# A change to a kernel

A Trainium2 kernel in raw Bass. Each change is traced through the code before it is run; then its result is given, and at the end why.

## The inputs

From the reference program:

~~~python
D_MODEL = 1024
BATCH = 1
SEQ = 256
DEPTH = 2
HEAD_DIM = 64
ROT_DIM = HEAD_DIM // 4
ROPE_THETA = 500000.0
NORM_EPS = 1e-6
Q_BLOCK = 128
D_FF = 2816
NEG_INF = -1e30
A_GROUPS = 4
A_CHUNK = 128
A_WIDTH = A_GROUPS * HEAD_DIM
B_HEADS = 12
B_KV_HEADS = 3
B_WIDTH = B_HEADS * HEAD_DIM
B_KV_WIDTH = B_KV_HEADS * HEAD_DIM
CMP_LEN = 32
CMP_STRIDE = 16
CMP_HIDDEN = 256
SLC_BLOCK = 64
SLC_TOPN = 8
WINDOW = 512
N_BRANCH = 3
FORCE_SCORE = 1e4
C_HEADS = 8
C_WIDTH = C_HEADS * HEAD_DIM
IDX_HEADS = 4
IDX_DIM = 32
IDX_ROT = IDX_DIM // 4
DSA_TOPK = 256
D_HEADS = 8
D_WIDTH = D_HEADS * HEAD_DIM
MOBA_BLOCK = 256
MOBA_TOPK = 3
EVEN_SPLITS = (2 * A_WIDTH, B_WIDTH) + (B_KV_WIDTH,) * 6 + (B_HEADS * N_BRANCH,)
ODD_SPLITS = (C_WIDTH, HEAD_DIM, HEAD_DIM, IDX_HEADS * IDX_DIM, IDX_DIM, IDX_HEADS, D_WIDTH, D_WIDTH, D_WIDTH)
EVEN_IN = sum(EVEN_SPLITS)
ODD_IN = sum(ODD_SPLITS)
MIX_OUT = A_WIDTH + B_WIDTH
N_EVEN = (DEPTH + 1) // 2
N_ODD = DEPTH // 2
RWKV_HEADS = 8
def setup_inputs(seed=0):
    out = dict(first_inputs(seed))
    for name, value in second_inputs(seed + 1).items():
        if name != "x":
            out[name + "_2"] = value
    return out
def setup_inputs(seed=0):
    import zlib
    import numpy as np
    out = dict(_drawn_inputs(seed))
    spreads = {}
    factors = {'rwkv_ln_g_2': 4.416,
     'rwkv_ln_b_2': 2.934,
     'vres_b_2': 81.53,
     'mla_q_norm_g_2': 8.0,
     'mla_kv_norm_g_2': 5.687,
     'mla_qk_norm_q_2': 8.0,
     'mla_qk_norm_k_2': 8.0,
     'gdn_norm_g_2': 3.225,
     'vres_mu_2': 8.0,
     'vres_down_2': 4.417,
     'vres_up_2': 4.374,
     'ple_norm_g_2': 2.668}
    for name, (base, spread) in spreads.items():
        noise = np.random.default_rng([zlib.crc32(name.encode()), seed]).standard_normal(out[name].shape)
        drawn = base * np.exp(spread * noise) if base else spread * noise
        out[name] = jnp.asarray(drawn.astype(out[name].dtype))
    for name, factor in factors.items():
        out[name] = (out[name] * factor).astype(out[name].dtype)
    return out
~~~

## The kernel

This version passes the check below. Parts that the changes do not touch are left out, as marked.

~~~python
from collections import namedtuple
from contextlib import ExitStack
import numpy as np
import concourse.bass as bass
from concourse import mybir
F32 = mybir.dt.float32
BF16 = mybir.dt.bfloat16
I32 = mybir.dt.int32
U32 = mybir.dt.uint32
ALU = mybir.AluOpType
ACT = mybir.ActivationFunctionType
AX = mybir.AxisListType.X
P = 128
S = 256
TB = S // P
D = 1024
KT = D // P
HD = 64
BANK = 512
GROUP = 256
A_WIDTH = 256
SEVEN_SPARE = 3 * 4 * BANK + 4 * BANK
UNIT = KT * GROUP
RING = 9 * UNIT
# ... lines 25 to 29 left out
FF_PAIRS = 11
def constant_table():
    r = np.arange(P)
    row, col = r[:, None], r[None, :]
# ... lines 34 to 63 left out
    where, at = {}, 0
# ... lines 65 to 68 left out
    return np.ascontiguousarray(np.concatenate(list(parts.values()), axis=1)), where
# ... lines 70 to 86 left out
    where, at = {}, 0
# ... lines 88 to 90 left out
    return np.ascontiguousarray(np.concatenate([np.asarray(a) for a in parts.values()], axis=1)), where
# ... lines 92 to 97 left out
    where, at = {}, 0
# ... lines 99 to 101 left out
    return np.ascontiguousarray(np.concatenate([np.asarray(a).ravel() for a in parts.values()])[None]), where
# ... lines 103 to 106 left out
    out, at = [], 0
# ... lines 108 to 119 left out
EVEN_CHUNKS = [512] * 4 + [420]
ODD_CHUNKS = [292] + [512] * 4
# ... lines 122 to 124 left out
RWKV_IN, MLA_IN, GDN_QKV = 1792, 416, 1536
def even_columns():
# ... lines 127 to 133 stand in the diff
def odd_columns():
    qc, kc, vc, qi, ki, wi, qd, kd, vd = (np.arange(n) + at for at, n in zip(
        (0, 512, 576, 640, 768, 800, 804, 1316, 1828), (512, 64, 64, 128, 32, 4, 512, 512, 512)))
    return np.concatenate([qi, ki, wi, kc, vc, qd, kd, qc, vd])
def merge_chunks(w_gate, branches, w_out):
    gates = [(0, 256), (D, 256), (256, 256), (D + 256, 256), (2 * D, 512), (512, 256), (768, 256), (D + 512, 512), (2 * D + 512, 512)]
# ... lines 140 to 142 left out
    return np.concatenate([np.ascontiguousarray(w).ravel() for w in out])
NE, QUAD, BLOCK, ROUNDS, GROUPS = 8, 4, 32, 3, 14
# ... lines 145 to 158 left out
    for at, (group, kind, i) in enumerate(mixture_units()):
# ... lines 160 to 170 left out
        for half in range(2):
# ... lines 172 to 216 left out
class Program:
    def __init__(self, nc, inp, tables):
# ... lines 219 to 222 left out
        self.before = None
        sb = lambda name, n: self.ctx.enter_context(nc.sbuf_tensor(name, [P, n], F32))
        self.ring = sb("ring", RING)
# ... lines 226 to 232 left out
        self.mean, self.rstd, self.warm = stats[:, 4:6], stats[:, 6:8], stats[:, 8:9]
# ... lines 234 to 240 left out
        self.psum = self.ctx.enter_context(nc.psum_tensor("psum", [P, 8, BANK], F32))
        self.x = self.x_sb[:].rearrange("p (b d) -> p b d", b=TB)
        self.xT = self.xT_sb[:].rearrange("p (k t) -> p k t", k=KT)
# ... lines 244 to 249 left out
        at, n = self.const_at[name]
        return self.consts[:, at:at + n]
    def col(self, name):
        at, n = self.col_at[name]
        return self.cols[:, at:at + n]
# ... lines 255 to 261 left out
        at, n = self.row_at[name]
# ... lines 263 to 268 left out
    def solo(self, engine, steps, loads=()):
# ... lines 270 to 276 left out
    def __init__(self, prog):
        self.prog = prog
# ... lines 279 to 287 left out
        self.block = self.block_ctx.__enter__()
        return self
    def semaphore(self, name):
        s = self.ctx.enter_context(self.prog.nc.semaphore(f"{name}_{self.number}"))
        self.sems.append(s)
        return s
# ... lines 294 to 297 left out
        self.prog.before = self
class Steps:
    def __init__(self, eng, sem):
        self.eng, self.sem, self.n = eng, sem, 0
# ... lines 302 to 306 left out
class Arena:
    def __init__(self, prog, at=0):
        self.prog, self.at = prog, at
    def take(self, *shape, align=1):
        n = int(np.prod(shape))
        assert self.at + n <= self.prog.arena_size, ("arena", self.at, n, self.prog.arena_size)
        v = self.prog.arena[:, self.at:self.at + n]
        self.at += n
        if len(shape) == 1:
            return v
        names = "abcd"[:len(shape)]
        kw = {names[i]: shape[i] for i in range(len(shape) - 1)}
        return v.rearrange(f"p ({' '.join(names)}) -> p {' '.join(names)}", **kw)
# ... lines 320 to 322 left out
    def __init__(self, prog, pieces):
        self.prog, self.pieces = prog, pieces
        self.arrived = {}
    def buffer(self, i):
        src, at = self.pieces[i]
        return self.prog.ring[:, at:at + src.shape[1]] if isinstance(at, int) else at
# ... lines 329 to 337 left out
    def wait(self, eng, i):
        eng.wait_ge(*self.arrived[i])
    def missing(self):
        return [i for i in range(len(self.pieces)) if i not in self.arrived]
def chunk_weights(prog, flat, widths, places, kt=KT):
    pieces, at = [], 0
# ... lines 344 to 347 left out
FFN_LAYOUTS = {
# ... lines 349 to 353 left out
    slots, sums = FFN_LAYOUTS[layout]
# ... lines 355 to 359 left out
    w.slots, w.sums, w.down = slots, sums, total + 1
    return w
def transposes(prog, sources, dst, width=P, gains=None):
    n = len(sources)
    banks = [(b, min(4, n - 4 * b)) for b in range(-(-n // 4))]
    with prog.phase() as ph:
        bank_full, emptied = ph.semaphore("bank_full"), [ph.semaphore("emptied_by_scalar"), ph.semaphore("emptied_by_vector")]
# ... lines 367 to 395 left out
    def __init__(self, prog, ph, xn, gain, scaled=True, rows=None, rstd=None):
        self.prog, self.xn, self.gain, self.scaled = prog, xn, gain, scaled
        self.rows, self.rstd = (prog.x, prog.rstd) if rows is None else (rows, rstd)
        self.piece_scaled, self.turned = ph.semaphore("piece_scaled"), ph.semaphore("turned")
        self.turned_by = [ph.semaphore("xT_by_scalar"), ph.semaphore("xT_by_vector")]
    def on_tensor(self, pe):
        prog = self.prog
        src = self.xn if self.scaled else prog.x
        for j in range(4):
            for b in range(TB):
                if self.scaled:
                    pe.wait_ge(self.piece_scaled, TB * j + b + 1)
                for i in range(2):
                    k = 2 * j + i
                    last = pe.transpose(prog.psum[:, 4 + j, i * S + b * P:i * S + (b + 1) * P],
                                        src[:, b, k * P:(k + 1) * P], prog.ident)
            last.then_inc(self.turned, 1)
# ... lines 413 to 416 left out
        prog = self.prog
# ... lines 418 to 431 left out
        prog = self.prog
# ... lines 433 to 439 left out
    def __init__(self, prog, ph, junk, order=None):
        self.prog, self.junk = prog, junk
        self.order = order or [(b, n) for b in range(TB) for n in range(2)]
        self.added, self.squared = ph.semaphore("added"), ph.semaphore("squared")
        self.mean_ready, self.rooted, self.rstd_ready = (ph.semaphore(n) for n in ("mean_ready", "rooted", "rstd_ready"))
    def on_scalar(self, act):
        prog = self.prog
# ... lines 447 to 456 left out
        prog = self.prog
# ... lines 458 to 463 left out
    def __init__(self, prog, ph, junk, order, gain, rows):
        self.prog, self.junk, self.order, self.gain, self.rows = prog, junk, order, gain, rows
        self.added, self.squared = ph.semaphore("added"), ph.semaphore("squared")
        self.gained, self.gained_squared = ph.semaphore("gained"), ph.semaphore("gained_squared")
        self.means_ready, self.rooted, self.rstds_ready = (ph.semaphore(n) for n in ("means_ready", "rooted", "rstds_ready"))
    def on_scalar(self, act):
        prog = self.prog
# ... lines 471 to 490 left out
        prog = self.prog
        first, both = prog.two_means[:, 0:2], prog.two_means[:, 2:4]
# ... lines 493 to 506 left out
        last = pe.transpose(prog.psum[:, bank, k * P:(k + 1) * P], prog.x[:, b, n * BANK + k * P:n * BANK + (k + 1) * P], prog.ident)
# ... lines 508 to 513 left out
    def __init__(self, prog, ph, junk, gain, banks, norm=True):
        self.prog, self.junk, self.gain, self.banks, self.norm = prog, junk, gain, banks, norm
        self.added, self.squared = ph.semaphore("added"), ph.semaphore("squared")
        self.turned, self.copied = ph.semaphore("first_rows_turned"), ph.semaphore("first_rows_copied")
    def on_tensor(self, pe, i):
        pe.wait_ge(self.added, i + 1)
        turn_block(self.prog, pe, FIRST_ROWS[i], self.banks[i]).then_inc(self.turned, 1)
    def on_scalar(self, act):
        prog = self.prog
# ... lines 523 to 534 left out
    def __init__(self, prog, ph, junk, gain, banks, blocks=LAST_ROWS, norm=True):
        self.prog, self.junk, self.gain, self.banks, self.blocks, self.norm = prog, junk, gain, banks, blocks, norm
        self.turned, self.copied = ph.semaphore("rows_turned"), ph.semaphore("rows_copied")
        self.squared, self.mean_ready, self.rooted, self.ready = (
            ph.semaphore(n) for n in ("entry_squared", "entry_mean_ready", "entry_rooted", "entry_rstd_ready"))
    def on_tensor(self, pe):
        for block, bank in zip(self.blocks, self.banks):
            turn_block(self.prog, pe, block, bank).then_inc(self.turned, 1)
    def wait_block(self, pe, block):
        if block in self.blocks:
            pe.wait_ge(self.copied, self.blocks.index(block) + 1)
    def on_vector(self, dve):
        for i, ((b, n), bank) in enumerate(zip(self.blocks, self.banks)):
# ... lines 548 to 554 left out
        for i, block in enumerate(self.blocks):
# ... lines 556 to 561 left out
        prog = self.prog
# ... lines 563 to 567 left out
def stay_busy(prog, pe, bank, n):
    zeros = prog.const("zero").bitcast(BF16)[:, 0:P]
    for _ in range(n):
        pe.matmul(prog.psum[:, bank, :], zeros, spread(zeros.unsqueeze(1), 4, P), start=True, stop=True)
PRODUCTS = ("P1", "P6", "P5", "P7", "P2", "P4", "P3")
FIRST_PRODUCTS = ("P1", "P2", "P5", "P6", "P7", "P4", "P3")
# ... lines 574 to 580 left out
def feed_forward(prog, weights, gain, factor=1.0, after=(), side=None, loads=None, meanwhile=None, fresh=False, exit_gain=None, then="rows", last_norm=None):
    total, psum, ring = FF_PAIRS, prog.psum, prog.ring
    mem = Arena(prog)
    base = mem.take(4096)
    entry_junk = base[:, 0:2 * BANK].rearrange("p (i n) -> p i n", i=2)
# ... lines 586 to 590 left out
    u2, v, first_gate, gate1, p1 = (mem.take(GROUP) for _ in range(5))
# ... lines 592 to 597 left out
        at = weights.slots[c % 3]
# ... lines 599 to 611 left out
        blocks = {"11": hT[:, g, 0, :], "12": hT[:, g, 1, :], "21": hT[:, g, 2, :], "22": hT[:, g, 3, :]}
# ... lines 613 to 617 left out
    made_at = lambda c, name: 7 * c + order_of(c).index(name) + 1
    posted_at = lambda c, name: 7 * c + POSTED[name]
    with prog.phase() as ph:
        made, turned, acc_made, pair_used = (ph.semaphore(n) for n in ("made", "blocks_turned", "acc_made", "pair_used"))
        x_mixed_done, summed, posted, first_posted = (
            ph.semaphore(n) for n in ("x_mixed", "weights_summed", "posted", "first_gate"))
        mixed, down_summed, settled = (ph.semaphore(n) for n in ("hidden_mixed", "down_summed", "settled"))
        silu_ready, copied, p1_copied = (ph.semaphore(n) for n in ("silu_ready", "hidden_copied", "p1_copied"))
        entry = Entry(prog, ph, entry_junk, gain, (6, 7, 3, 4), FIRST_ROWS + LAST_ROWS if fresh else LAST_ROWS)
# ... lines 627 to 804 left out
            def sums_behind(c, i):
                if c < total - 1:
                    sum_up(c + 1, i)
                else:
                    sum_down(0, i)
# ... lines 810 to 842 left out
                dve.tensor_tensor(u2, p1, bank("P6"), ALU.add).then_inc(posted, 1)
# ... lines 844 to 846 left out
                dve.tensor_tensor(v, bank("P7"), u2, ALU.add).then_inc(posted, 1)
                dve.wait_ge(posted, posted_at(c, "v"))
                dve.tensor_tensor(up[:, 1, :], bank("P5"), v, ALU.add).then_inc(posted, 1)
            def finish(c):
                dve.wait_ge(made, made_at(c, "P4"))
                dve.tensor_tensor(gate1, v, bank("P4"), ALU.subtract).then_inc(posted, 1)
# ... lines 853 to 942 left out
BLOCK_PRODUCTS = ("P1", "P2", "P5", "P6", "P3", "P7", "P4")
BLOCK_FACTORS = {"P1": ("11", "11"), "P2": ("12", "21"), "P3": ("S4", "22"), "P4": ("22", "T4"),
                 "P5": ("S1", "T1"), "P6": ("S2", "T2"), "P7": ("S3", "T3")}
class SevenProducts:
    def __init__(self, prog, ph, weights, lhsT, banks, mem, order=BLOCK_PRODUCTS):
        self.prog, self.weights, self.banks, self.order = prog, weights, banks, order
        low, high, half = slice(0, KT // 2), slice(KT // 2, KT), KT // 2
# ... lines 950 to 956 left out
        self.mixed, self.summed, self.made = (ph.semaphore(n) for n in ("rows_mixed", "weights_summed", "blocks_made"))
    def bank(self, name):
        return self.prog.psum[:, self.banks[name], :]
    def wait_made(self, eng, name):
        eng.wait_ge(self.made, self.order.index(name) + 1)
    def mix_on_vector(self, dve, i):
        out, a, b, op = (("S1", "21", "22", ALU.add), ("S2", "S1", "11", ALU.subtract),
                         ("S4", "12", "S2", ALU.subtract), ("S3", "11", "21", ALU.subtract))[i]
        if i in (1, 2):
            dve.wait_ge(self.mixed, i)
        dve.tensor_tensor(self.a[out], self.a[a], self.a[b], op).then_inc(self.mixed, 1)
    def sum_on_vector(self, dve, i):
        out, a, b = (("T1", "12", "11"), ("T2", "22", "T1"), ("T3", "22", "12"), ("T4", "T2", "21"))[i]
        if i == 0:
            self.weights.wait(dve, 0)
            self.weights.wait(dve, 1)
        elif i in (1, 3):
            dve.wait_ge(self.summed, i)
        dve.tensor_tensor(self.w[out], self.w[a], self.w[b], ALU.subtract).then_inc(self.summed, 1)
    def on_tensor(self, pe, name, wait_rows=None, fresh=True):
        left, right = BLOCK_FACTORS[name]
        if left[0] == "S":
            pe.wait_ge(self.mixed, {"S1": 1, "S2": 2, "S4": 3, "S3": 4}[left])
        if right[0] == "T":
            pe.wait_ge(self.summed, int(right[1]))
        else:
            self.weights.wait(pe, int(right[1]) - 1)
        for k in range(KT // 2):
            if wait_rows:
                wait_rows(k)
# ... lines 987 to 992 stand in the diff
        p1_copied, settled = ph.semaphore("p1_copied"), ph.semaphore("settled")
        seven = SevenProducts(prog, ph, weights, lhsT, {"P1": 0, "P2": 1, "P5": 2, "P6": 3, "P3": 4, "P7": 6, "P4": 7}, spare)
        tail = Exit(prog, ph, junk, gain, (5, 0))
        @ph.block.tensor
        def _(pe):
            for name in BLOCK_PRODUCTS:
                seven.on_tensor(pe, name)
                if name == "P6":
                    tail.on_tensor(pe, 0)
                elif name == "P7":
                    pe.wait_ge(p1_copied, 1)
                    tail.on_tensor(pe, 1)
        @ph.block.scalar
        def _(act):
            seven.wait_made(act, "P1")
            act.activation(p1, seven.bank("P1"), ACT.Copy).then_inc(p1_copied, 1)
            tail.on_scalar(act)
        @ph.block.vector
        def _(dve):
# ... lines 1012 to 1022 left out
            dve.wait_ge(p1_copied, 1)
            add(0, 0, p1).then_inc(settled, 1)
            seven.wait_made(dve, "P2")
            dve.wait_ge(settled, 1)
            add(0, 0, seven.bank("P2")).then_inc(tail.added, 1)
            seven.wait_made(dve, "P5")
            add(0, 1, seven.bank("P5")).then_inc(settled, 1)
            add(1, 1, seven.bank("P5")).then_inc(settled, 1)
# ... lines 1031 to 1046 left out
class Group:
    def __init__(self, jobs, places, opens, hide=None, mask=None, gate=None, out=()):
        self.jobs, self.places, self.opens, self.hide, self.mask, self.gate, self.out = jobs, places, opens, hide, mask, gate, out
        self.half = len(jobs[0])
        self.count = 2 * self.half
        self.n = jobs[0][0][1].shape[1]
        self.keys, self.blocks = min(self.n, P), -(-self.n // P)
        self.banks = {bank for bank, at in places}
class OutputTurn:
    def __init__(self, source, dst):
        self.source, self.dst = source, dst
def attention(prog, groups, mem, plain=None):
# ... lines 1059 to 1061 left out
    least, sums = mem.take(4, 16), mem.take(4, 16)
# ... lines 1063 to 1072 left out
    with prog.phase() as ph:
# ... lines 1074 to 1077 left out
        plain_turned, plain_copied = ph.semaphore("plain_turned"), ph.semaphore("plain_copied")
        @ph.block.tensor
        def _(pe):
            def score(i, g):
# ... lines 1082 to 1087 left out
                for j in range(g.half):
                    for x in range(2):
                        qT, kT, _ = g.jobs[x][j]
                        last = pe.matmul(psum[:, 2 * (i % 2) + x, j * g.n:(j + 1) * g.n], qT, kT, start=g.mask is None, stop=True,
                                         skip_group_check=g.mask is not None)
# ... lines 1093 to 1225 left out
def causal_groups(prog, heads, mask, out):
    groups = []
    pairs = len(heads[0])
# ... lines 1229 to 1237 left out
class RopeTables:
    def __init__(self, prog):
        self.prog = prog
        n1, n2 = prog.const_at["freq"][1], prog.const_at["freq2"][1]
        self.n1, self.n = n1, n1 + n2
        prog.cos = prog.rope[:, 0:TB * self.n].rearrange("p (b f) -> p b f", b=TB)
        prog.sin = prog.rope[:, TB * self.n:2 * TB * self.n].rearrange("p (b f) -> p b f", b=TB)
# ... lines 1245 to 1247 left out
    def begin(self, ph):
        self.step, self.wrapped_angles, self.tables = ph.semaphore("rope_step"), ph.semaphore("wrapped_angles"), ph.semaphore("rope_tables")
# ... lines 1250 to 1288 left out
def rotate_to(do, prog, v, to, first, half, work, done, count):
# ... lines 1290 to 1302 left out
def heads_of(z, at, n, width=HD):
    return z[:, :, at:at + n * width].rearrange("p b (h d) -> p b h d", h=n)
def twice(do, dst, src):
    do(do.eng.tensor_copy(dst[:, :, :, 0, :], src), do.eng.tensor_copy(dst[:, :, :, 1, :], src))
def even_mixer(prog, w_in, w_out, w_next, exit_gain):
    NH, NG = 12, 3
    PAIRS6 = NH // 2
    NC = 15
    KC, VC, Q5, A, KS, Q0, VS, VW, GL = 0, 256, 512, 640, 1152, 1536, 2176, 2368, 2560
    KPOS, FIRST = 1152, 6
    mem = Arena(prog)
# ... lines 1314 to 1316 left out
    rot = mem.take(TB, 18 * HD)
    work = mem.take(2 * TB * 8 * 8)
# ... lines 1319 to 1345 stand in the diff
        padded, summed, sums_copied, sums_turned, hid, made, copied = (
            ph.semaphore(n) for n in ("padded", "summed", "sums_copied", "sums_turned", "hidden_done", "made", "copied"))
# ... lines 1348 to 1384 stand in the diff
                    for b in range(TB):
                        last = pe.transpose(psum[:, bank, i * S + b * P:i * S + (b + 1) * P], source(b), prog.ident)
                last.then_inc(turned, 1)
            def turn_sums():
                pe.wait_ge(sums_copied, 1)
                for t in range(2):
                    last = pe.transpose(psum[:, 5, t * P:(t + 1) * P], sums[:, t * P:(t + 1) * P], prog.ident)
                last.then_inc(sums_turned, 1)
            entry.on_tensor(pe)
# ... lines 1394 to 1401 stand in the diff
            chunk(2)
            prog.wait_load(pe, "cmp_w1", "cmp_w2")
# ... lines 1404 to 1410 left out
            last.then_inc(summed, 1)
# ... lines 1412 to 1415 left out
            last.then_inc(made, 1)
# ... lines 1417 to 1420 left out
            last.then_inc(made, 1)
            pe.wait_ge(masked, 1)
            pe.wait_ge(scaled, TB)
            for b in range(TB):
# ... lines 1425 to 1427 left out
                last.then_inc(mixed, 1)
            pe.wait_ge(rotated, 2)
            pe.wait_ge(unturned, 2)
            for i in range(2):
                pe.wait_ge(copied, i + 1)
                turn(4 + i, [lambda b, t=t: rot[:, b, 3 * i * HD + t * HD:3 * i * HD + t * HD + P] for t in range(2)])
            for i, p in enumerate((5, 0)):
                pe.wait_ge(gated_out, 4 * (i + 1))
                turn(6 + i, (lambda b: raw_pair(b, p), lambda b: rot_pair(b, p)))
# ... lines 1437 to 1448 stand in the diff
            if f < 5:
                return kT[:, 2 * (f - 3):2 * (f - 3) + 2, :].rearrange("p i t -> p (i t)")
            return qT[:, (5, 0, 1, 2, 3, 4)[f - 5]].rearrange("p i t -> p (i t)")
        fill_bank = lambda f: 4 + f if f < 3 else 4 + (f - 3) % 4
        @ph.block.scalar
        def _(act):
            def fill(f):
# ... lines 1456 to 1495 stand in the diff
        def gather(eng, x, done):
            name = ("cmp_pos_k", "cmp_pos_v")[x]
            n = 0
            for par in range(2):
                half = slice(par * HD, (par + 1) * HD)
                for first, count, g in ((0, 3, 0),) if par == 0 else ((0, 2, 1), (2, 1, 0)):
                    t = kcvcT[half, 3 * x + first:3 * x + first + count, :].rearrange("p g (n m) -> p g n m", m=16)
# ... lines 1503 to 1512 left out
        def _(dve):
            do = Steps(dve, step)
            def fill(f):
                dve.wait_ge(turned, f + 1)
                if f >= 5:
# ... lines 1518 to 1557 stand in the diff
            dve.tensor_copy(v_cmp[0:NC], psum[0:NC, 5, 0:NG * HD].rearrange("p (g d) -> p g d", g=NG)).then_inc(copied, 1)
            for b in range(TB):
                dve.wait_ge(mixed, b + 1)
                for g in range(4):
                    c = slice(g * HD, (g + 1) * HD)
                    dve.scalar_tensor_tensor(o[:, b, c], psum[:, 6 + b, c], prog.col("sgu_b")[:, g:g + 1],
# ... lines 1564 to 1571 stand in the diff
            for b in range(TB):
                cg = gates[:, b, :].rearrange("p (h n) -> p h n", n=3)[:, :, 0]
                do(dve.tensor_scalar(cg, cg, prog.const("cmp_any")[:, b:b + 1], None, ALU.mult))
        @ph.block.gpsimd
        def _(pool):
            plain = lambda v, at, n: v[:, :, at:at + n * HD].rearrange("p b (h d) -> p b h d", h=n)[:, :, :, 16:HD]
# ... lines 1578 to 1597 stand in the diff
    groups = []
    turned_o = Arena(prog, max(mem.at, o_end + SEVEN_SPARE))
    oT = turned_o.take(KT, S)
    gate_of = lambda b: gates[:, b, :].rearrange("p (x h n) -> p x n h", x=2, n=3)
    place = lambda p: (6 + p // 4, p % 4 * P)
    for b in range(TB):
        rows, n = slice(b * P, (b + 1) * P), (b + 1) * P
# ... lines 1605 to 1626 left out
def odd_mixer(prog, w_in, w_out, w_next, exit_gain):
    NH, NI, ID, TOP = 8, 4, 32, 64
    QI, KI, WI, KC, VC, QD, KD, QC, VD = (0, 128, 160, 164, 228, 292, 804, 1316, 1828)
# ... lines 1630 to 1632 left out
    work = mem.take(2 * TB * NH * 8)
# ... lines 1634 to 1636 left out
    xn_at = mem.at
# ... lines 1638 to 1642 left out
    xn = Arena(prog, xn_at).take(TB, D)
# ... lines 1644 to 1647 left out
    proj = lambda c, tb: psum[:, (2 * c + tb) % 4, 0:ODD_CHUNKS[c]]
    with prog.phase() as ph:
        bank_full, z_ready, z_vector = ph.semaphore("bank_full"), ph.semaphore("z_by_scalar"), ph.semaphore("z_by_vector")
        rotated, doubled, turned = ph.semaphore("rotated"), ph.semaphore("doubled"), ph.semaphore("tiles_turned")
        turned_by = [ph.semaphore("copied_by_scalar"), ph.semaphore("copied_by_vector")]
        logits, rectified, step = ph.semaphore("logits"), ph.semaphore("rectified"), ph.semaphore("vector_step")
        entry = Entry(prog, ph, xn.rearrange("p b (i n) -> p (b i) n", i=2)[:, 0:2], prog.col("mix_norm1"), (6, 7))
# ... lines 1655 to 3109 left out
    def __init__(self, prog):
        self.prog, self.at = prog, 0
    def take(self, *shape):
        n = int(np.prod(shape))
        assert self.at + n <= RING, ("ring", self.at, n)
        v = self.prog.ring[:, self.at:self.at + n]
        self.at += n
        if len(shape) == 1:
            return v
        names = "abcd"[:len(shape)]
        kw = {names[i]: shape[i] for i in range(len(shape) - 1)}
        return v.rearrange(f"p ({' '.join(names)}) -> p {' '.join(names)}", **kw)
# ... lines 3122 to 3502 left out
    def __init__(self, prog, stream, gain, side):
        self.prog, self.stream, self.gain, self.side = prog, stream, gain, side
        self.mem = Arena(prog)
        self.router = self.mem.take(KT, NE)
# ... lines 3507 to 3509 left out
    def buffer(self, c):
        return self.prog.ring[:, SLOT_AT[2 * c]:SLOT_AT[2 * c] + 2 * UNIT]
    def wait(self, eng, c):
        pass
# ... lines 3514 to 3946 left out
    def __init__(self, prog, layer):
        self.prog, self.layer, self.loaded = prog, layer, False
# ... lines 3949 to 3964 left out
    def on_tensor(self, pe, b, bank):
        if b == 0:
            self.prog.wait_load(pe, f"pT{self.layer}", f"ple_proj{self.layer}")
        else:
            pe.wait_ge(self.taken, 2 * b)
        for n in range(2):
            for i in range(2):
                last = pe.matmul(self.prog.psum[:, bank + n, :], self.pT[:, i, b * P:(b + 1) * P],
                                 self.proj[:, i, n * BANK:(n + 1) * BANK], start=(i == 0), stop=(i == 1))
        last.then_inc(self.made, 1)
# ... lines 3975 to 4186 left out
~~~

## The check

Each version is built for the chip and then run in the instruction-level simulator with its race detector on. The run must end, and the outputs must be finite and agree with the reference within bounds. A version can fail by a data race, a semaphore race, a deadlock, NaN or inf, wrong values, a read of memory that it has not written, or a refusal by the build. The simulator fills memory that was never written with NaN and refuses most reads of bytes that still belong to an earlier tile. The race detector takes semaphore waits and drains, with what follows from them, as order. Queue order serves between TensorE's matmuls and transposes, except in the row-tile case below; on another engine it does not order a compute instruction's write after an earlier compute instruction's read, whatever the distance. It also counts as data races, when nothing orders them, two engines on one PSUM bank and 32-partition quadrant, reads included; two matmuls from different row tiles of one tiling mode into one bank and quadrant; and two Pool instructions in which different Q7 cores both read or both write the same 16 partitions, the cores being counted from each operand's start partition. A wait on an engine's compute instruction covers its earlier compute instructions. Most reads of SBUF or PSUM bytes last written under another tensor's name are refused, padding included.

## Change 1, to the kernel above

~~~diff
--- before.py
+++ after.py
@@ -127,7 +127,7 @@
     a, q, kc, vc, ks, vs, kw, vw, gl = (np.arange(n) + at for at, n in zip(
         (0, 512, 1280, 1472, 1664, 1856, 2048, 2240, 2432), (512, 768, 192, 192, 192, 192, 192, 192, 36)))
     pairs = q.reshape(2, 6, HD).transpose(1, 0, 2).reshape(6, P)
-    return np.concatenate([kc, vc, pairs[5], a, ks, kw, pairs[:5].ravel(), vs, vw, gl])
+    return np.concatenate([kc, pairs[5][:HD], vc, pairs[5][HD:], a, ks, kw, pairs[:5].ravel(), vs, vw, gl])
 def even_rows():
     heads = np.arange(A_WIDTH, D).reshape(2, 6, HD).transpose(1, 0, 2)
     return np.concatenate([np.arange(A_WIDTH), heads.ravel()])
@@ -987,6 +987,124 @@
             last = pe.matmul(self.bank(name), self.a[left][:, k, :], self.w[right][:, k, :], start=(fresh and k == 0), stop=(k == KT // 2 - 1),
                              skip_group_check=not fresh)
         last.then_inc(self.made, 1)
+CHUNK_BANK = {"P1": 0, "P2": 0, "P6": 1, "P5": 2, "P3": 2, "P7": 3, "P4": 1}
+CHUNK_POSTED = (None, "u2", "v", "c22", "c21", "c12")
+class BlockedChunks:
+    def __init__(self, prog, ph, weights, widths, z, bases, sums, mixes, temps):
+        self.prog, self.weights, self.widths, self.z, self.bases, self.sums, self.temps = prog, weights, widths, z, bases, sums, temps
+        low, high = slice(0, KT // 2), slice(KT // 2, KT)
+        self.x = {"11": prog.xT[:, low, 0:P], "12": prog.xT[:, high, 0:P], "21": prog.xT[:, low, P:S], "22": prog.xT[:, high, P:S]}
+        self.x.update({f"S{i + 1}": mixes[:, i] for i in range(4)})
+        self.made, self.mixed, self.summed, self.p1_copied, self.posted, self.settled = (ph.semaphore(n) for n in (
+            "blocks_made", "rows_mixed", "weights_summed", "p1_copied", "blocks_posted", "chunks_settled"))
+    def order(self, c):
+        return PRODUCTS if c else FIRST_PRODUCTS
+    def made_at(self, c, name):
+        return 7 * c + self.order(c).index(name) + 1
+    def posted_at(self, c, name):
+        return 1 if name == "c11" else 5 * c + 1 + CHUNK_POSTED.index(name)
+    def half(self, c):
+        return self.widths[c] // 2
+    def bank(self, c, name):
+        n, h = CHUNK_BANK[name], self.half(c)
+        if c == 0 and name == "P2":
+            n = 4
+        return self.prog.psum[:, n, 0:h]
+    def block(self, c, b, n):
+        at = self.bases[c] + n * self.half(c)
+        return self.z[:, b, at:at + self.half(c)]
+    def factor(self, c, name):
+        h = self.half(c)
+        if name in ("T1", "T2", "T4"):
+            return self.sums[("T1", "T2", "T4").index(name)][:, :, 0:h]
+        w = self.weights.buffer(c).rearrange("p (k n) -> p k n", k=KT)
+        i, j = {"11": (0, 0), "12": (0, 1), "21": (1, 0), "22": (1, 1), "T3": (0, 1)}[name]
+        return w[:, i * KT // 2:(i + 1) * KT // 2, j * h:(j + 1) * h]
+    def on_tensor(self, pe, c, name):
+        left, right = BLOCK_FACTORS[name]
+        if name == "P1":
+            self.weights.wait(pe, c)
+            if c == 1:
+                pe.wait_ge(self.posted, self.posted_at(0, "u2"))
+            if c:
+                pe.wait_ge(self.settled, 4 * (c - 1) + 2)
+        elif name == "P6" and c:
+            pe.wait_ge(self.posted, self.posted_at(c - 1, "c21"))
+        elif name == "P5" and c:
+            pe.wait_ge(self.posted, self.posted_at(c - 1, "c12"))
+        elif name == "P7" and c:
+            pe.wait_ge(self.posted, self.posted_at(c - 1, "v"))
+        elif name == "P4":
+            pe.wait_ge(self.posted, self.posted_at(c, "u2"))
+        elif name == "P2" and c:
+            pe.wait_ge(self.p1_copied, c + 1)
+        elif name == "P3":
+            pe.wait_ge(self.posted, self.posted_at(c, "c22"))
+        if left[0] == "S":
+            pe.wait_ge(self.mixed, {"S1": 1, "S2": 2, "S3": 3, "S4": 4}[left])
+        if right[0] == "T":
+            pe.wait_ge(self.summed, 4 * c + int(right[1]))
+        fresh = name != "P3" and not (name == "P2" and c)
+        a, w = self.x[left], self.factor(c, right)
+        for k in range(KT // 2):
+            last = pe.matmul(self.bank(c, name), a[:, k, :], w[:, k, :], start=(fresh and k == 0), stop=(k == KT // 2 - 1),
+                             skip_group_check=True)
+        last.then_inc(self.made, 1)
+    def copy_p1(self, act, c):
+        act.wait_ge(self.made, self.made_at(c, "P1"))
+        if c:
+            act.wait_ge(self.posted, self.posted_at(c - 1, "u2"))
+        act.activation(self.temps(c)[0][:, 0:self.half(c)], self.bank(c, "P1"), ACT.Copy).then_inc(self.p1_copied, 1)
+    def settle(self, act, c, name, func=ACT.Copy):
+        b, n = {"c22": (1, 1), "c11": (0, 0), "c21": (1, 0), "c12": (0, 1)}[name]
+        to = of = self.block(c, b, n)
+        if name == "c11" and c:
+            act.wait_ge(self.made, self.made_at(c, "P2"))
+            of = self.bank(c, "P1")
+        else:
+            act.wait_ge(self.posted, self.posted_at(c, name))
+        act.activation(to, of, func, scale=self.prog.rstd[:, b:b + 1]).then_inc(self.settled, 1)
+    def mix_on_vector(self, dve, i):
+        out, a, b, op = (("S1", "21", "22", ALU.add), ("S2", "S1", "11", ALU.subtract),
+                         ("S3", "11", "21", ALU.subtract), ("S4", "12", "S2", ALU.subtract))[i]
+        if i in (1, 3):
+            dve.wait_ge(self.mixed, i)
+        dve.tensor_tensor(self.x[out], self.x[a], self.x[b], op).then_inc(self.mixed, 1)
+    def sum_on_vector(self, dve, c, i):
+        out, a, b = (("T1", "12", "11"), ("T2", "22", "T1"), ("T3", "22", "12"), ("T4", "T2", "21"))[i]
+        if i == 0:
+            self.weights.wait(dve, c)
+        elif i in (1, 3):
+            dve.wait_ge(self.summed, 4 * c + i)
+        if c and i != 2:
+            dve.wait_ge(self.made, self.made_at(c - 1, ("P5", "P6", None, "P4")[i]))
+        dve.tensor_tensor(self.factor(c, out), self.factor(c, a), self.factor(c, b), ALU.subtract).then_inc(self.summed, 1)
+    def post(self, dve, c, name):
+        h = self.half(c)
+        p1, u2, v = (t[:, 0:h] for t in self.temps(c))
+        if name == "u2":
+            dve.wait_ge(self.made, self.made_at(c, "P6"))
+            dve.wait_ge(self.p1_copied, c + 1)
+            last = dve.tensor_tensor(u2, p1, self.bank(c, "P6"), ALU.add)
+        elif name == "v":
+            dve.wait_ge(self.made, self.made_at(c, "P7"))
+            dve.wait_ge(self.posted, self.posted_at(c, "u2"))
+            last = dve.tensor_tensor(v, self.bank(c, "P7"), u2, ALU.add)
+        elif name == "c22":
+            dve.wait_ge(self.made, self.made_at(c, "P5"))
+            dve.wait_ge(self.posted, self.posted_at(c, "v"))
+            last = dve.tensor_tensor(self.block(c, 1, 1), self.bank(c, "P5"), v, ALU.add)
+        elif name == "c11":
+            dve.wait_ge(self.made, self.made_at(c, "P2"))
+            dve.wait_ge(self.p1_copied, 1)
+            last = dve.tensor_tensor(self.block(c, 0, 0), self.bank(c, "P2"), p1, ALU.add)
+        elif name == "c21":
+            dve.wait_ge(self.made, self.made_at(c, "P4"))
+            last = dve.tensor_tensor(self.block(c, 1, 0), v, self.bank(c, "P4"), ALU.subtract)
+        else:
+            dve.wait_ge(self.made, self.made_at(c, "P3"))
+            last = dve.tensor_tensor(self.block(c, 0, 1), u2, self.bank(c, "P3"), ALU.add)
+        last.then_inc(self.posted, 1)
 def add_projection(prog, weights, lhsT, junk, gain, mem, spare):
     p1, u2, v = (mem.take(BANK) for _ in range(3))
     with prog.phase() as ph:
@@ -1319,27 +1437,29 @@
     ssq, scale, gates = mem.take(TB), mem.take(TB), mem.take(TB, 36)
     kcvcT = mem.take(6, S)
     kT = mem.take(4, S)
-    xn_at = mem.at
     qT = mem.take(PAIRS6, 2, S)
     blocks = mem.take(2, 16, HD)
     sums, hidden = mem.take(S), mem.take(2, P)
     k_cmp, v_cmp = mem.take(NG * NC), mem.take(NG, HD)
     squares = mem.take(256)
-    xn = Arena(prog, xn_at).take(TB, D)
+    weight_sums = [prog.ring[:, RING - 2048 + i * 1024:RING - 1024 + i * 1024].rearrange("p (k n) -> p k n", k=KT // 2) for i in range(2)]
+    weight_sums.append(mem.take(KT // 2, GROUP))
     assert mem.at <= prog.arena_size - EVEN_WEIGHTS
+    row_mixes = qT[:, 1:5].rearrange("p i r t -> p i (r t)").rearrange("p i (k t) -> p i k t", k=KT // 2)
+    entry_junk = kcvcT[:, 0:4].rearrange("p (i m) t -> p i (m t)", i=2)
     spare = prog.even_weights
+    first_temps = kT.rearrange("p i t -> p (i t)")[:, 0:3 * GROUP].rearrange("p (i n) -> p i n", i=3)
+    last_temps = spare[:, 0:3 * GROUP].rearrange("p (i n) -> p i n", i=3)
     w1 = spare[:, 0:2 * 16 * 256].rearrange("p (x l h) -> p x l h", x=2, l=16)
     w2k = spare[:, 8192:8448].rearrange("p (t d) -> p t d", t=2)
     w2v = spare[:, 8448:8576].rearrange("p (t d) -> p t d", t=2)
     wT = spare[:, 8576:9088].rearrange("p (g t) -> p g t", g=4)
     sgu_gain = spare[:, 9088:9344]
     psum = prog.psum
-    proj = lambda c, tb: psum[:, (2 * c + tb) % 4, 0:EVEN_CHUNKS[c]]
     raw_pair = lambda b, p: z[:, b, Q5:Q5 + P] if p == 5 else z[:, b, Q0 + p * P:Q0 + (p + 1) * P]
     rot_pair = lambda b, p: rot[:, b, (16 if p == 5 else 6 + 2 * p) * HD:(18 if p == 5 else 8 + 2 * p) * HD]
     with prog.phase() as ph:
-        bank_full, z_scalar, z_vector = ph.semaphore("bank_full"), ph.semaphore("z_by_scalar"), ph.semaphore("z_by_vector")
-        doubled, unturned, rotated = ph.semaphore("doubled"), ph.semaphore("plain_copied"), ph.semaphore("rotated")
+        q5_moved, doubled, unturned, rotated = ph.semaphore("q5_moved"), ph.semaphore("doubled"), ph.semaphore("plain_copied"), ph.semaphore("rotated")
         turned = ph.semaphore("tiles_turned")
         turned_by = [ph.semaphore("copied_by_scalar"), ph.semaphore("copied_by_vector")]
         gathered = [ph.semaphore("keys_gathered"), ph.semaphore("values_gathered")]
@@ -1348,37 +1468,27 @@
         squared, mean_ready, rooted, scaled, mixed, gated_out = (
             ph.semaphore(n) for n in ("squared", "mean_ready", "rooted", "v_scaled", "mixed", "gated_out"))
         gate_ready, step, masked = ph.semaphore("gate_ready"), ph.semaphore("vector_step"), ph.semaphore("w_masked")
-        entry = Entry(prog, ph, xn.rearrange("p b (i n) -> p (b i) n", i=2)[:, 0:2], prog.col("mix_norm0"), (6, 7))
+        entry = Entry(prog, ph, entry_junk, prog.col("mix_norm0"), (6, 7))
+        blocks_of = BlockedChunks(prog, ph, w_in, EVEN_CHUNKS, z, (0, A, KPOS, KPOS + 512, VS), weight_sums, row_mixes,
+                                  lambda c: [(first_temps if c < 3 else last_temps)[:, i, :] for i in range(3)])
         @ph.block.sync
         def _(sp):
             for i in w_in.missing():
                 if i >= 4:
-                    sp.wait_ge(bank_full, TB * (i - 3))
+                    sp.wait_ge(blocks_of.made, 7 * (i - 3))
                 w_in.start(sp, i)
-            sp.wait_ge(bank_full, TB * 4)
+            sp.wait_ge(blocks_of.made, 7 * 4)
             w_out.start(sp, 0)
-            sp.wait_ge(bank_full, TB * 5)
+            sp.wait_ge(blocks_of.made, 7 * 5)
             w_out.start(sp, 1)
             for i in range(3):
                 w_next.start(sp, i)
         @ph.block.tensor
         def _(pe):
             def chunk(c):
-                w_in.wait(pe, c)
-                n = EVEN_CHUNKS[c]
-                w = w_in.buffer(c).rearrange("p (k n) -> p k n", k=KT)
-                for tb in range(TB):
-                    if c in (2, 4):
-                        pe.wait_ge((z_scalar, z_vector)[tb], {(2, 0): 1, (2, 1): 1, (4, 0): 4, (4, 1): 2}[c, tb])
-                    if c == 3:
-                        pe.wait_ge(z_scalar, 2 + tb)
-                    for k in range(KT):
-                        if c == 0 and tb == 1 and k % 4 == 0:
-                            entry.wait_block(pe, (1, k // 4))
-                        last = pe.matmul(proj(c, tb), prog.xT[:, k, tb * P:(tb + 1) * P], w[:, k, :],
-                                         start=(k == 0), stop=(k == KT - 1))
-                    last.then_inc(bank_full, 1)
-                    if c == 3 and tb == 0:
+                for name in blocks_of.order(c):
+                    blocks_of.on_tensor(pe, c, name)
+                    if c == 3 and name == "P7":
                         turn_sums()
             def turn(bank, sources):
                 for i, source in enumerate(sources):
@@ -1394,8 +1504,6 @@
             chunk(0)
             chunk(1)
             pe.wait_ge(doubled, 1)
-            pe.wait_ge(z_scalar, 1)
-            pe.wait_ge(z_vector, 1)
             tile = lambda t: (lambda b: z[:, b, (t // 3) * VC + t % 3 * HD:(t // 3) * VC + t % 3 * HD + P])
             for f in range(3):
                 turn(4 + f, (tile(2 * f), tile(2 * f + 1)))
@@ -1437,12 +1545,12 @@
             chunk(4)
             pe.wait_ge(rotated, 3)
             pe.wait_ge(unturned, 3)
-            pe.wait_ge(z_scalar, 5)
+            pe.wait_ge(blocks_of.settled, 16)
             for p in range(1, 5):
                 f = 6 + p
                 pe.wait_ge(turned_by[f % 2], (f - 4) // 2 + 1)
                 turn(4 + (p - 1), (lambda b: raw_pair(b, p), lambda b: rot_pair(b, p)))
-            stay_busy(prog, pe, 2, 5)
+            stay_busy(prog, pe, 3, 5)
         def fill_to(f):
             if f < 3:
                 return kcvcT[:, 2 * f:2 * f + 2, :].rearrange("p i t -> p (i t)")
@@ -1456,40 +1564,39 @@
                 act.wait_ge(turned, f + 1)
                 act.activation(fill_to(f), psum[:, fill_bank(f), :], ACT.Copy, scale=-SCORE_SCALE if f >= 5 else 1.0)\
                    .then_inc(turned_by[0], 1)
+            def settle(c, func=ACT.Copy):
+                for name in ("c22", "c11", "c21", "c12"):
+                    blocks_of.settle(act, c, name, func)
             entry.on_scalar(act)
+            blocks_of.copy_p1(act, 0)
             act.wait_ge(entry.ready, 1)
-            act.wait_ge(bank_full, 1)
-            act.activation(z[:, 0, 0:512].rearrange("p (x n) -> p x n", x=2)[:, :, 0:192],
-                           proj(0, 0)[:, 0:384].rearrange("p (x n) -> p x n", x=2), ACT.Copy, scale=prog.rstd[:, 0:1])
-            act.activation(z[:, 0, Q5:Q5 + P], proj(0, 0)[:, 384:512], ACT.Copy, scale=prog.rstd[:, 0:1]).then_inc(z_scalar, 1)
-            for tb in range(TB):
-                act.wait_ge(bank_full, 3 + tb)
-                act.activation(z[:, tb, A:A + 512], proj(1, tb), ACT.Gelu_apprx_tanh, scale=prog.rstd[:, tb:tb + 1]).then_inc(z_scalar, 1)
+            settle(0)
+            blocks_of.copy_p1(act, 1)
+            settle(1, ACT.Gelu_apprx_tanh)
             fill(0)
             fill(2)
+            blocks_of.copy_p1(act, 2)
             for tb in range(TB):
-                act.wait_ge(z_scalar, 2 + tb)
+                act.wait_ge(blocks_of.settled, 8)
                 if tb:
                     act.wait_ge(squared, 1)
                 act.activation(squares, z[:, tb, A + 256:A + 512], ACT.Square, scale=1.0 / 16,
                                accum_out=ssq[:, tb:tb + 1]).then_inc(squared, 1)
-            act.wait_ge(bank_full, 5)
-            act.activation(z[:, 0, KPOS:KPOS + 512], proj(2, 0), ACT.Copy, scale=prog.rstd[:, 0:1]).then_inc(z_scalar, 1)
+            settle(2)
             act.wait_ge(mean_ready, 1)
             act.activation(scale, ssq, ACT.Sqrt).then_inc(rooted, 1)
             act.wait_ge(summed, 1)
             act.activation(sums, psum[:, 4, 0:S], ACT.Copy).then_inc(sums_copied, 1)
-            act.wait_ge(bank_full, 7)
-            act.activation(z[:, 0, KPOS + 512:KPOS + 1024], proj(3, 0), ACT.Copy, scale=prog.rstd[:, 0:1]).then_inc(z_scalar, 1)
+            blocks_of.copy_p1(act, 3)
             act.wait_ge(sums_turned, 1)
             act.activation(hidden.rearrange("p t n -> p (t n)"), psum[:, 5, 0:S], ACT.Gelu_apprx_tanh).then_inc(hid, 1)
+            settle(3)
             fill(4)
             fill(6)
-            act.wait_ge(bank_full, 9)
-            act.activation(z[:, 0, VS:VS + 420], proj(4, 0), ACT.Copy, scale=prog.rstd[:, 0:1]).then_inc(z_scalar, 1)
+            blocks_of.copy_p1(act, 4)
+            settle(4)
             act.activation(prog.warm, prog.ident[:, 0:1], ACT.Sigmoid)
-            act.wait_ge(z_scalar, 6)
-            act.wait_ge(z_vector, 4)
+            act.wait_ge(blocks_of.settled, 20)
             act.activation(gates, z[:, :, GL:GL + 36], ACT.Sigmoid).then_inc(gate_ready, 1)
             fill(8)
             fill(10)
@@ -1518,40 +1625,60 @@
                     dve.tensor_scalar(fill_to(f), psum[:, fill_bank(f), :], -SCORE_SCALE, None, ALU.mult).then_inc(turned_by[1], 1)
                 else:
                     dve.tensor_copy(fill_to(f), psum[:, fill_bank(f), :]).then_inc(turned_by[1], 1)
+            def sums_behind(c, *which):
+                for i in which:
+                    if c < len(EVEN_CHUNKS):
+                        blocks_of.sum_on_vector(dve, c, i)
+            post = lambda c, *names: [blocks_of.post(dve, c, name) for name in names]
+            blocks_of.sum_on_vector(dve, 0, 0)
             entry.on_vector(dve)
+            dve.wait_ge(entry.copied, len(entry.blocks))
+            blocks_of.mix_on_vector(dve, 0)
+            blocks_of.sum_on_vector(dve, 0, 1)
+            blocks_of.mix_on_vector(dve, 1)
             entry.mean_on_vector(dve)
+            blocks_of.mix_on_vector(dve, 2)
+            blocks_of.sum_on_vector(dve, 0, 2)
             entry.invert_on_vector(dve)
+            blocks_of.sum_on_vector(dve, 0, 3)
+            blocks_of.mix_on_vector(dve, 3)
+            post(0, "c11", "u2")
+            sums_behind(1, 0, 1)
+            post(0, "v", "c22", "c21")
+            sums_behind(1, 2, 3)
+            post(0, "c12")
             prog.wait_load(dve, "sgu_wT", "sgu_norm", "consts")
             dve.tensor_tensor(wT, wT, spread(prog.const("incl").unsqueeze(1), 4, P), ALU.mult).then_inc(masked, 1)
-            dve.wait_ge(entry.ready, 1)
-            dve.wait_ge(bank_full, 2)
-            dve.tensor_scalar(z[:, 1, 0:512].rearrange("p (x n) -> p x n", x=2)[:, :, 0:192],
-                              proj(0, 1)[:, 0:384].rearrange("p (x n) -> p x n", x=2), prog.rstd[:, 1:2], None, ALU.mult)
-            dve.tensor_scalar(z[:, 1, Q5:Q5 + P], proj(0, 1)[:, 384:512], prog.rstd[:, 1:2], None, ALU.mult).then_inc(z_vector, 1)
-            dve.wait_ge(z_scalar, 1)
-            dve.wait_ge(z_vector, 1)
+            dve.wait_ge(q5_moved, 1)
             rotate_to(do, prog, heads_of(z, Q5, 2), heads_of(rot, 16 * HD, 2), 0, 8, work, rotated, 1)
+            post(1, "u2", "v", "c22")
+            sums_behind(2, 0, 1)
+            post(1, "c21")
+            sums_behind(2, 2, 3)
+            post(1, "c12")
             fill(1)
             dve.wait_ge(turned_by[0], 1)
             dve.wait_ge(turned_by[1], 1)
             gather(dve, 0, gathered[0])
-            dve.wait_ge(bank_full, 6)
-            dve.tensor_scalar(z[:, 1, KPOS:KPOS + 512], proj(2, 1), prog.rstd[:, 1:2], None, ALU.mult).then_inc(z_vector, 1)
-            dve.wait_ge(z_scalar, 4)
-            dve.wait_ge(z_vector, 2)
-            rotate_to(do, prog, heads_of(z, KPOS, 8), heads_of(rot, 0, 8), 0, 8, work, rotated, 2)
+            post(2, "u2", "v", "c22")
+            sums_behind(3, 0, 1)
+            post(2, "c21")
+            sums_behind(3, 2, 3)
+            post(2, "c12")
             dve.wait_ge(squared, TB)
             dve.tensor_scalar(ssq, ssq, EPS, None, ALU.add).then_inc(mean_ready, 1)
+            dve.wait_ge(blocks_of.settled, 12)
+            rotate_to(do, prog, heads_of(z, KPOS, 8), heads_of(rot, 0, 8), 0, 8, work, rotated, 2)
             dve.wait_ge(rooted, 1)
             do(dve.reciprocal(scale, scale))
             for b in range(TB):
                 v = z[:, b, A + 256:A + 512]
                 dve.scalar_tensor_tensor(v, v, scale[:, b:b + 1], sgu_gain, ALU.mult, ALU.mult).then_inc(scaled, 1)
-            dve.wait_ge(bank_full, 8)
-            dve.tensor_scalar(z[:, 1, KPOS + 512:KPOS + 1024], proj(3, 1), prog.rstd[:, 1:2], None, ALU.mult).then_inc(z_vector, 1)
-            dve.wait_ge(z_scalar, 5)
-            dve.wait_ge(z_vector, 3)
-            rotate_to(do, prog, heads_of(z, KPOS + 512, 8), heads_of(rot, 8 * HD, 8), 0, 8, work, rotated, 3)
+            post(3, "u2", "v", "c22")
+            sums_behind(4, 0, 1)
+            post(3, "c21")
+            sums_behind(4, 2, 3)
+            post(3, "c12")
             dve.wait_ge(made, 1)
             dve.tensor_copy(k_cmp, psum[:, 4, 0:NG * NC]).then_inc(copied, 1)
             dve.wait_ge(made, 2)
@@ -1564,8 +1691,9 @@
                                              z[:, b, A + g * HD:A + (g + 1) * HD], ALU.add, ALU.mult).then_inc(gated_out, 1)
             fill(3)
             fill(5)
-            dve.wait_ge(bank_full, 10)
-            dve.tensor_scalar(z[:, 1, VS:VS + 420], proj(4, 1), prog.rstd[:, 1:2], None, ALU.mult).then_inc(z_vector, 1)
+            dve.wait_ge(blocks_of.settled, 16)
+            rotate_to(do, prog, heads_of(z, KPOS + 512, 8), heads_of(rot, 8 * HD, 8), 0, 8, work, rotated, 3)
+            post(4, "u2", "v", "c22", "c21", "c12")
             fill(7)
             fill(9)
             dve.wait_ge(gate_ready, 1)
@@ -1578,20 +1706,19 @@
             for x in range(2):
                 last = pool.memset(blocks[:, x, :, NG * NC:HD], 0.0)
             last.then_inc(padded, 1)
-            pool.wait_ge(z_scalar, 1)
-            pool.wait_ge(z_vector, 1)
             first = z[:, :, 0:512].rearrange("p b (x n) -> p b x n", x=2)
+            pool.wait_ge(blocks_of.settled, 4)
+            pool.tensor_copy(z[:, :, Q5:Q5 + P].rearrange("p b (x n) -> p b x n", x=2), first[:, :, :, 192:256]).then_inc(q5_moved, 1)
+            pool.wait_ge(q5_moved, 1)
             pool.tensor_copy(first[:, :, :, 192:256], first[:, :, :, 0:64]).then_inc(doubled, 1)
             pool.tensor_copy(plain(rot, 16 * HD, 2), plain(z, Q5, 2)).then_inc(unturned, 1)
             pool.wait_ge(turned_by[0], 2)
             pool.wait_ge(turned_by[1], 1)
             pool.wait_ge(unturned, 1)
             gather(pool, 1, gathered[1])
-            pool.wait_ge(z_scalar, 4)
-            pool.wait_ge(z_vector, 2)
+            pool.wait_ge(blocks_of.settled, 12)
             pool.tensor_copy(plain(rot, 0, 8), plain(z, KPOS, 8)).then_inc(unturned, 1)
-            pool.wait_ge(z_scalar, 5)
-            pool.wait_ge(z_vector, 3)
+            pool.wait_ge(blocks_of.settled, 16)
             pool.tensor_copy(plain(rot, 8 * HD, 8), plain(z, KPOS + 512, 8)).then_inc(unturned, 1)
             pool.wait_ge(unturned, 3)
             pool.wait_ge(gathered[1], 6)
~~~

### Trace

1. The diff, in order.
- `even_columns`: chunk 0 becomes kc, first half of pair 5, vc, second half.
- `BlockedChunks`: seven products per chunk in PSUM banks 0-3, with bank 4 for the first P2. Semaphores: made, mixed, summed, p1_copied, posted, settled.
- Allocation: `xn` goes. `weight_sums` takes ring 16384:18432 plus 1024 arena columns. `row_mixes` is on qT[1:5], `entry_junk` on kcvcT[0:4], temps on kT and then on `spare[0:768]`.
- Sync waits become 7, 28, 35 on `made`.
- Tensor: `chunk`, waits on `settled`, `stay_busy` in bank 3.
- Scalar, vector: copy_p1/settle, and sums/mixes/posts.
- Pool: moves pair 5, then doubles keys.

2. Columns. Chunk 0 gives z[0:192]=kc, z[192:256]=q5 low, z[256:448]=vc, z[448:512]=q5 high. Pool waits settled 4 and copies `first[:, :, :, 192:256]` into Q5=512:640, low then high. It then waits q5_moved 1 before overwriting 192:256 with columns 0:64. That wait orders the write after the earlier read. DVE rotates Q5 only after q5_moved 1. Bases 0, 640, 1152, 1664, 2176 match the old destinations; the last chunk ends at 2596 = GL+36.

3. Algebra. u2=P1+P6, v=u2+P7, c22=v+P5, c11=P1+P2, c21=v-P4, c12=u2+P5+P3. P3 starts with no clear on bank 2, which holds P5 with its bits set, so c12 is complete. P2 for c>0 adds to P1 in bank 0; for c=0 it has bank 4 and DVE adds p1. P4 restarts bank 1. The sums T1=12-11, T2=22-T1, T3=22-12, T4=T2-21 agree with `SevenProducts`. T3 overwrites w12: could it pass T1's read? The i=1 step waits summed 4c+1, so T1 has finished. No product reads plain 12.

4. Counts. posted for c=0: c11 1, u2 2, v 3, c22 4, c21 5, c12 6. For c=1: u2 7 up to c12 11, equal to 5c+1+index; for c=4: 22 to 26. made ends at 35, summed at 20, settled at 20. Each semaphore has one incrementing engine, so no value can be met by mixed increments.

5. Banks, chunk 1. Bank 0: P1 waits settled 2, after act's copy_p1(0); P2 waits p1_copied 2. Chunk 2's P1 waits settled 6, which includes act's read of bank 0 for c11(1). Bank 1: P4 waits u2, the next P6 waits c21. Bank 2: P3 waits c22, the next P5 waits c12. Bank 3: the next P7 waits v. Bank 4: DVE's c11 post precedes u2(0), and PE has passed P4(0)'s wait before turn(4). Entry uses 6 and 7. `stay_busy` in bank 3 follows P3(4), whose wait on c22(4) covers v(4). No two engines meet in a bank.

6. Temps. Does DVE write u2(c) while its own c12(c-1) still reads u2? On `posted`, P6(c) waits only for c21(c-1), so `made` does not order it. The other wait is p1_copied c+1. Act runs settle(c-1), including the wait on posted c12(c-1), before copy_p1(c): settle(0), copy_p1(1); settle(1), copy_p1(2); settle(3), copy_p1(4). That closes both u2 and v. p1(c) waits u2(c-1), and c11(0) was posted before u2(0).

7. Temps for c≥3 lie on w1 in `spare`. Act waits `summed` 1 to copy the sums, and copy_p1(3) comes after; DVE writes u2(3) only after p1_copied 4. The w1-reading matmuls precede that increment as far as the printed lines show; their body is left out. Temps for c<3 on kT: fill(3) and fill(4) come after turns gated by rotated 2, itself after settled 12 and so after c12(2).

8. Row mixes: S2 waits mixed 1, S4 waits mixed 3, and the first mix waits all of entry.copied. Rows 0 of xT are read at once by P1 and P2, as the old first half of chunk 0 did with no wait. P4(0) reads x22 with no entry wait of its own, but u2(0) depends on P6, hence S2, hence entry.copied. qT[1:5] is refilled by f=7..10, transposed after chunk 4 on PE, so the fills' `turned` waits cover P3(4)'s reads. `entry_junk` is written by squares; DVE's mean step and the later `turned` waits order the kcvcT fills behind.

9. Weight sums. T1 for c waits P5(c-1), T2 waits P6(c-1), T4 waits P4(c-1). DVE's own reads are covered by summed waits 4c+1 and 4c+3. Ring: four 4096-column chunks end at 16384 if packed, leaving 2048 columns. Piece 4 starts at made 7; P4 and P7 depended on all chunk 0 sums, so DVE's accesses are covered too. Is w_out piece 0, started at made 28, in the tail while chunk 4 uses it? The places are left out; nothing printed puts it there. Arena growth is 1024 columns against an assert whose total cannot be formed.

10. Deadlock at chunk 3. PE does P1, P6, P5, P7, then turn_sums waits sums_copied. P1(3) needs settled 10; sums(3) were made during DVE's post(2). Act passes settle(2), then mean_ready, which DVE gives after post(2) and `squared`; then summed, from before chunk 3; then the sums copy. copy_p1(3) finds P1 made, P2(3) proceeds, and hid precedes settle(3). DVE waits settled 12 and rooted before post(3), neither of which needs post(3).

11. Chunk 4. DVE finishes post(3) with sums(4), then waits made, mixed and turned 4 and 6, all before chunk(4) on PE. Rotation 3 needs settled 16, from act's settle(3). P4(4) waits u2(4), posted after rotation 3, and DVE needs nothing from PE past P6 for it. Act's fill(4), fill(6) precede copy_p1(4), their turns being earlier on PE. Start: act's entry needs DVE's mean, which waits on no product. No cycle appears.

12. Initialisation and operands. rstd is read by act after entry.ready 1; gates wait settled 20. Each posted tensor_tensor has one PSUM input. Half of 420 is 210, within the 256-wide sums. Pool touches only SBUF, with equal partition ranges. fp32 recombination adds rounding like that already in the feed-forward.

13. The forecast is a pass. The riskiest new access is DVE's rewrite of u2 over its own earlier read, closed by `dve.wait_ge(self.p1_copied, c + 1)` through act's settle order. What remains open are the unprinted ring places, a possible data race, and the arena total.

Verdict before the run: it passes the check (chance of passing: 77 in 100).

### Result

The version passed the check. It also gave the right result on a Trainium2 chip.

## Why change 1 passed

A near version failed with a data race:

~~~text
PsumBankConflict: PSUM bank conflict (core 0): DVE READ(psum) and the earlier PE WRITE(psum) both use PSUM bank 3, partitions 0-31, and nothing orders them: the earlier instruction is PE instruction #441 and engine DVE is only synchronized with PE instructions through #437.
Prior Instruction I-1676 :  PE Matmult out=[dt.float32@psum_set+1792:[[4096, 128], [1, 256]]] in=[dt.float32@arena_set+17793:[[27928, 128], [1, 256]], dt.float32@xT_norm_set+1920:[[2048, 128], [1, 128]]] start_tensor_calc=False stop_tensor_calc=True tile_size=(128, 128) tile_position=(0, 0)  update:S[blocks_made_2]++1
[cut]
~~~

From that version to this one:

~~~diff
--- before.py
+++ after.py
@@ -988,5 +988,5 @@
                              skip_group_check=not fresh)
         last.then_inc(self.made, 1)
-CHUNK_BANK = {"P1": (0, 0), "P2": (0, 0), "P6": (1, 0), "P5": (2, 0), "P3": (2, 0), "P7": (3, 0), "P4": (3, GROUP)}
+CHUNK_BANK = {"P1": 0, "P2": 0, "P6": 1, "P5": 2, "P3": 2, "P7": 3, "P4": 1}
 CHUNK_POSTED = (None, "u2", "v", "c22", "c21", "c12")
 class BlockedChunks:
@@ -1009,6 +1009,6 @@
         n, h = CHUNK_BANK[name], self.half(c)
         if c == 0 and name == "P2":
-            n = (4, 0)
-        return self.prog.psum[:, n[0], n[1]:n[1] + h]
+            n = 4
+        return self.prog.psum[:, n, 0:h]
     def block(self, c, b, n):
         at = self.bases[c] + n * self.half(c)
@@ -1030,9 +1030,11 @@
                 pe.wait_ge(self.settled, 4 * (c - 1) + 2)
         elif name == "P6" and c:
-            pe.wait_ge(self.posted, self.posted_at(c - 1, "u2"))
+            pe.wait_ge(self.posted, self.posted_at(c - 1, "c21"))
         elif name == "P5" and c:
             pe.wait_ge(self.posted, self.posted_at(c - 1, "c12"))
         elif name == "P7" and c:
-            pe.wait_ge(self.posted, self.posted_at(c - 1, "c21"))
+            pe.wait_ge(self.posted, self.posted_at(c - 1, "v"))
+        elif name == "P4":
+            pe.wait_ge(self.posted, self.posted_at(c, "u2"))
         elif name == "P2" and c:
             pe.wait_ge(self.p1_copied, c + 1)
@@ -1549,5 +1551,5 @@
                 pe.wait_ge(turned_by[f % 2], (f - 4) // 2 + 1)
                 turn(4 + (p - 1), (lambda b: raw_pair(b, p), lambda b: rot_pair(b, p)))
-            stay_busy(prog, pe, 2, 5)
+            stay_busy(prog, pe, 3, 5)
         def fill_to(f):
             if f < 3:
~~~

The easiest place to break is P4. It is issued while DVE is still adding up earlier products, so its bank must not be one DVE is reading.

The near version placed P7 at `(3, 0)` and P4 at `(3, GROUP)`, with no wait on `posted` for P4. Its message fits chunk 0. The output offset 1792 is 3·512 + 256. The moving operand comes from the arena, where T4 lies. `xT_norm_set+1920` is the k = 3 slice of the block `"22"` (1152 + 3·256). In `FIRST_PRODUCTS` P4 directly follows P7, so with four matmuls each, #437 ends P7 and #441 ends P4. The DVE read is likely `self.bank(c, "P7")` in the `v` post, whose wait on `made` is only for P7. Disjoint columns do not help: the message and the PSUM page both count bank and 32-partition quadrant.

Here `"P7": 3, "P4": 1` separates them. Bank 1 held P6, which only the `u2` post reads, and P4 now waits `self.posted_at(c, "u2")`, 2 in chunk 0. The next P6 waits for `c21`, DVE's read of P4, and the next P7 waits for `v`. The wait for `u2` closes no cycle: that post itself waits only for P6 and the P1 copy, and what stands ahead of them in the DVE and scalar queues needs no product from this P4 on, as steps 10 and 11 trace for chunks 3 and 4. Collision of the near version on a chip is not run.

The trace in hindsight. Step 5 decided it: "Bank 1: P4 waits u2, the next P6 waits c21" is the protection the near version lacked. Its bank 3 line, "the next P7 waits v", is the other half. Recounted: posted 6, 11 and 26 after chunks 0, 1 and 4; made 35; settled 20; summed 20.

Step 7 rested on the left-out w1 matmuls, step 9 on the left-out ring places and arena sizes, and step 8 partly on the unprinted bodies of `Entry`. The passing run settles these for the checker: no race was reported in the ring tail or on w1, and the arena assert held. Step 13 named the u2 rewrite as the riskiest access. Its closing line is right, though the near run failed at the bank placement instead.

To carry over. When matmul products are packed into fewer PSUM banks, list for each product every engine still reading that bank, other columns included, and find the wait on that read before the matmul. Check the first chunk's product order separately.
